# A change to a kernel

A Trainium2 kernel in raw Bass for eight cores. Each change is traced through the code before it is run; then its result is given, and at the end why.

## The inputs

From the reference program:

~~~python
D_MODEL = 1024
BATCH = 1
SEQ = 4096
DEPTH = 1
GRID_W = 64
CTX_LEN = 256
D_MIX = D_MODEL
D_A = D_MIX // 2
D_B = D_MIX - D_A
CHUNK = 128
SGU_GROUPS = 4
SGU_CH = D_A // SGU_GROUPS
NA_HEAD_DIM = 64
NA_HEADS = D_B // NA_HEAD_DIM
WIN_R = 8
WIN_C = 16
D_IN = 3 * D_A + 4 * D_B
BRANCH_WIDTHS = (D_A, D_A, D_A, D_B, D_B, D_B, D_B)
SPLIT_POINTS = tuple(int(s) for s in np.cumsum(BRANCH_WIDTHS)[:-1])
KV_START = 3 * D_A + D_B
KV_END = 3 * D_A + 3 * D_B
EPS = 1e-6
NEG_INF = -1e30
kernel_name = "hybrid_sgu_natten_prefix_block"
_drawn_inputs = setup_inputs
def setup_inputs(seed: int = 0) -> dict:
    key = jax.random.key(seed)
    ks = jax.random.split(key, 16)
    f32 = jnp.float32
    nrm = lambda k, shape: jax.random.normal(k, shape, dtype=f32)
    return {
        "x": nrm(ks[0], (BATCH, SEQ, D_MODEL)),
        "c": nrm(ks[1], (BATCH, D_MODEL)),
        "ctx": nrm(ks[2], (BATCH, CTX_LEN, D_MODEL)),
        "c_ctx": nrm(ks[3], (D_MODEL,)),
        "w_ada": nrm(ks[4], (DEPTH, D_MODEL, 3 * D_MODEL)) * (0.5 * D_MODEL ** -0.5),
        "b_ada": nrm(ks[5], (DEPTH, 3 * D_MODEL)) * 0.02,
        "norm_g": 1.0 + 0.02 * nrm(ks[6], (DEPTH, D_MODEL)),
        "w_in": nrm(ks[7], (DEPTH, D_MODEL, D_IN)) * D_MODEL ** -0.5,
        "sgu_norm_g": 1.0 + 0.02 * nrm(ks[8], (DEPTH, D_A)),
        "w_spatial": nrm(ks[9], (DEPTH, SGU_GROUPS, CHUNK, CHUNK)) * CHUNK ** -0.5,
        "b_spatial": nrm(ks[10], (DEPTH, SGU_GROUPS, CHUNK)) * 0.02,
        "q_norm_g": 1.0 + 0.02 * nrm(ks[11], (DEPTH, NA_HEAD_DIM)),
        "k_norm_g": 1.0 + 0.02 * nrm(ks[12], (DEPTH, NA_HEAD_DIM)),
        "rpb": nrm(ks[13], (DEPTH, NA_HEADS, 2 * WIN_R - 1, 2 * WIN_C - 1)) * 0.02,
        "w_out": nrm(ks[14], (DEPTH, D_MIX, D_MODEL)) * D_MIX ** -0.5,
    }
def setup_inputs(seed=0):
    import zlib
    import numpy as np
    out = dict(_drawn_inputs(seed))
    spreads = {}
    factors = {'ctx': 5.773,
     'b_ada': 6.379,
     'norm_g': 8.0,
     'sgu_norm_g': 8.0,
     'b_spatial': 8.0,
     'q_norm_g': 8.0,
     'k_norm_g': 8.0,
     'rpb': 8.0}
    for name, (base, spread) in spreads.items():
        noise = np.random.default_rng([zlib.crc32(name.encode()), seed]).standard_normal(out[name].shape)
        drawn = base * np.exp(spread * noise) if base else spread * noise
        out[name] = __import__('jax').numpy.asarray(drawn.astype(out[name].dtype))
    for name, factor in factors.items():
        out[name] = (out[name] * factor).astype(out[name].dtype)
    return out
~~~

## The kernel

This version passes the check below. Parts that the changes do not touch are left out, as marked.

~~~python
from contextlib import ExitStack
import numpy as np
import concourse.bass as bass
from concourse import mybir
F32 = mybir.dt.float32
F32R = mybir.dt.float32r
ACT = mybir.ActivationFunctionType
ALU = mybir.AluOpType
AX = mybir.AxisListType
CORES = 8
P = 128
D = 1024
KT = D // P
SEQ, CTX = 4096, 256
DA = 512
GROUPS = 4
H, DH = 8, 64
GW = 64
ROWS = SEQ // GW // CORES
OWN = ROWS * GW
OT = OWN // P
WR, WC = 8, 16
RPR, RPC = 2 * WR - 1, 2 * WC - 1
SLOTS = 2 * ROWS
LT = SLOTS * GW // P
TILES = LT + CTX // P
GR, HC = 4, 32
NG = OWN // P
KR, KC = GR + WR - 1, HC + WC // 2
LAT = KR * KC
KEYS = LAT + CTX
CR = 3
CHUNKS = [(r * KC, min(CR, KR - r) * KC) for r in range(0, KR, CR)] + [(LAT, P), (LAT + P, P)]
LC = len(CHUNKS) - 2
TR = KR + GR - 1
TPAD = HC - WC // 2
TW = RPC + 2 * TPAD + 1
ITEMS = NG * H
EPS = 1e-6
MASKED = 1e30
HIGHEST = 3.0e38
FIRST = OT
LATE = FIRST - 1
RAW = 4
EARLY_SUMS = 2
LATE_WEIGHTS = 7
BRING = 4
NKV, NIN, NW = 2 * KT, 7 * KT, 9 * KT
C_NORM, C_SHIFT, C_SCALE, C_GATE, C_COND, C_GQ, C_GK, NCOL = (*(i * KT for i in range(5)), 6 * KT, 6 * KT + 1, 6 * KT + 2)
SLOT_OF = [GR + 2 * i for i in range(OT)] + [0, 2, GR + ROWS, GR + ROWS + 2]
B_COND = (2, 6)
B_X = ((4, 1), (0, 5), (2, 3), (4, 1))
B_RSTD = 4
B_TURN = (1, 2, 3)
FIRST_K, FIRST_V = (7, 5, 0, 1), (6, 2, 3)
COL_BANKS, TOK_BANKS = (0, 1, 2, 3), (4, 5, 6, 7)
B_SCORE = (2, 0)
B_PT, B_O = 4, (6, 7)
B_OUT = ((2, 3), (0, 1), (4, 5), (6, 7))
HALF = KT // 2
STEPS = [[(k, c) for c in range(4)] for k in range(HALF)] + [[(k, c) for k in range(HALF, KT)] for c in range(4)]
QUERY_TURNS = {0: (0, 1), 1: (2,), 3: (3,)}
POOL_SPLITS = range(NKV + 2 * KT, NKV + 3 * KT)
def k_bank(t):
    return FIRST_K[t] if t < FIRST else (7 if t % 2 else 5)
def v_bank(t):
    return FIRST_V[t] if t < LATE else (6 if t % 2 else 0)
def key_turns(t, job):
    late = [(LATE, "v"), (FIRST, "k"), (FIRST, "v"), (FIRST + 1, "k"), (FIRST + 1, "v")]
    return late.index((t, job)) if (t, job) in late else t - 1 if job == "k" else None
def turn_bank(t):
    return B_TURN[(t + 1) % 3]
def build_program(nc):
    def inp(name, shape):
        return nc.dram_tensor(name, shape, F32, kind="ExternalInput").ap()
# ... lines 76 to 85 left out
    rpb_d = inp("rpb_rows", [NG // 2, H * TR * TW])
    mask_d = inp("mask", [NG, P, LAT])
    y_d = nc.dram_tensor("y", [OWN, D], F32, kind="ExternalOutput").ap()
    v_d = nc.dram_tensor("v_rows", [SLOTS, GW, DA], F32, kind="Internal").ap()
    table_d = nc.dram_tensor("bias_tables", [NG, HC, H * TR, KC], F32, kind="Internal").ap()
    es = ExitStack()
    def sb(name, shape, dt=F32, stack=es):
        return stack.enter_context(nc.sbuf_tensor(name, shape, dt))
    def overlay(name, *stages):
        made, most = [], 0
        for stage in stages:
            with ExitStack() as here:
                made.append([sb(n, s, dt, here) for n, s, dt in stage])
            most = max(most, sum(int(np.prod(s[1:])) for _, s, _ in stage))
        sb(name, [P, most])
        return made
    def sem(name):
        return es.enter_context(nc.semaphore(name))
# ... lines 104 to 112 left out
    h_sumsq, h_meansq, h_rstd = (sb(n, [P, 2, H]) for n in ("h_sumsq", "h_meansq", "h_rstd"))
    v_sumsq, v_meansq, v_rstd = (sb(n, [P, OT, GROUPS]) for n in ("v_sumsq", "v_meansq", "v_rstd"))
    least, den, rden = sb("least", [P, 2]), sb("den", [P, 2, H]), sb("rden", [P, H])
    w_a = sb("w_a", [P, KT, 2, DA], F32R)
    raw = [sb(f"w_raw{i}", [P, DA]) for i in range(RAW)]
    act_hi, act_lo = sb("act_hi", [P, KT, OWN], F32R), sb("act_lo", [P, KT, OWN], F32R)
    v_ctx = sb("v_ctx", [P, CTX // P, DA])
# ... lines 120 to 130 left out
    (cond_latent, cond_context), (qkn0, qkn1, _, squares), at_scores = overlay(
        "at_scores", [("cond_latent", [P, D], F32), ("cond_context", [P, D], F32)],
        [("qkn0", [P, DA], F32), ("qkn1", [P, DA], F32), ("context_pad", [P, D], F32), ("squares", [P, DA], F32)],
        [("scores0", [P, KEYS], F32), ("scores1", [P, KEYS], F32)]
        + [(f"v_win{i}", [P, DA], F32) for i in (2, 3, 7)])
    cond, qkn, scores = (cond_latent, cond_context), (qkn0, qkn1), at_scores[:2]
    (normed_first, _, x_third, weighted0, normed_second, weighted1, x_fourth), streaming, spreading, gating, attending = overlay(
        "at_stream",
        [("normed_first", [P, D], F32), ("start_pad", [P, D], F32)]
# ... lines 140 to 142 left out
        + [("v_sb0", [P, DA], F32), ("v_sb1", [P, DA], F32)],
        [("spread_pad", [P, OT * DA], F32), ("gate_cond", [P, D], F32), ("gate_tanh", [P, D], F32),
         ("branch_pad", [P, 2 * OWN], F32), ("w_gate0", [P, D], F32), ("w_gate1", [P, D], F32)],
        [("v_gate", [P, OT, DA], F32), ("mixed", [P, GROUPS, OWN], F32), ("branch0", [P, OWN], F32),
         ("branch1", [P, OWN], F32)],
        [("bias0", [P, KEYS], F32), ("bias1", [P, KEYS], F32), ("v_win0", [P, DA], F32),
         ("bias_pad", [P, OT * DA - 2 * KEYS - DA], F32),
         ("p_T0", [P, len(CHUNKS), P], F32), ("p_T1", [P, len(CHUNKS), P], F32)]
        + [(f"v_win{i}", [P, DA], F32) for i in (4, 5, 6)]
        + [("bias2", [P, KEYS], F32), ("bias3", [P, KEYS], F32), ("v_win1", [P, DA], F32)])
    x_cols, hf0, hf1, s_hi0, s_hi1, s_lo0, s_lo1, v_sb0, v_sb1 = streaming
    weighted_context = (weighted0, weighted1)
    hf, s_hi, s_lo, v_sb = (hf0, hf1), (s_hi0, s_hi1), (s_lo0, s_lo1), (v_sb0, v_sb1)
    gate_cond, gate_tanh, w_gate = spreading[1], spreading[2], spreading[4:6]
    v_gate, mixed, branch = gating[0], gating[1], gating[2:4]
    bias0, bias1, v_win0, _, p_T0, p_T1, *v_win456, bias2, bias3, v_win1 = attending
    bias, p_T = (bias0, bias1, bias2, bias3), (p_T0, p_T1)
    v_win = ((v_win0, v_win1, *at_scores[2:4]), (*v_win456, at_scores[4]))
    (junk,), (ws_T, bs_bc, sgu_bc), (mask0, mask1, o_div) = overlay(
        "at_spatial", [("junk", [P, D], F32)],
        [("ws_T", [P, GROUPS, P], F32), ("bs_bc", [P, GROUPS, P], F32), ("sgu_bc", [P, DA], F32)],
        [("mask0", [P, LAT], F32), ("mask1", [P, LAT], F32), ("o_div", [P, DA], F32)])
    mask = (mask0, mask1)
    branch += [v_win[1][LC - 1], o_div]
    banks = es.enter_context(nc.psum_tensor("banks", [P, 8, DA], F32))
    bank_pairs = banks[:].rearrange("p b c -> p (b c)")
    cols_in, spatial_in = sem("cols_in"), sem("spatial_in")
# ... lines 170 to 174 left out
    v_out = [sem(f"v_out{i}") for i in range(2)]
    table_out = sem("table_out")
    vwin_in = [[sem(f"v_win_in{i}_{j}") for j in range(LC)] for i in range(2)]
    bias_in = [sem(f"bias_in{i}") for i in range(BRING)]
# ... lines 179 to 195 left out
    turned, turned_hi, turned_split = sem("qk_turned"), sem("qk_turned_hi"), sem("qk_turned_split")
    v_copied, q_copied = sem("v_copied"), sem("q_copied")
# ... lines 198 to 200 left out
    mix_done, mix_biased = sem("mix_done"), sem("mix_biased")
    ua_done, ua_gelued = sem("ua_done"), sem("ua_gelued")
    branch_used = sem("branch_used")
    ga_done, ga_tanhed, ga_silued, outa_made, outa_rounded = (
        sem("ga_done"), sem("ga_tanhed"), sem("ga_silued"), sem("outa_made"), sem("outa_rounded"))
    gate_tanhed, gate_cond_ready, gate_used, gate_summed, gate_spread, gate_made = (
        sem(n) for n in ("gate_tanhed", "gate_cond_ready", "gate_used", "gate_summed",
                         "gate_spread", "gate_made"))
    bias_cleared, bias_ready = sem("bias_cleared"), sem("bias_ready")
# ... lines 210 to 216 left out
    def w_slot(n):
        if n < NKV:
            return (w_b if n % 2 else w_a)[:, n // 2]
        return w_a[:, n % KT]
    def x_place(t):
        return {2: x_third, 3: x_fourth}.get(t, x_t[t % 2])
    def x_arrived(t):
        return (x_in[t], 16) if t < FIRST else (x_in[t % 2], 16 * (t // 2))
    def x_norm_count(t):
        return (x1_normed, 1) if t == 1 else (x_normed, max(t, 1))
    def taken(t, half):
        if t < 2:
            return x_taken_act, 2 * t + half + 1
        return (x_taken_dve, t - 1) if half else (x_taken_act, t + 3)
    def x_square_count(t):
        return t + 1 - (t >= 1) - (t >= 3)
    def normed_place(t):
        return (normed_first, normed_second, x_third, x_fourth)[t]
    def split_count(n):
        if n in POOL_SPLITS:
            return w_split_pool, n - POOL_SPLITS.start + 1
        return w_split, n + 1 - (len(POOL_SPLITS) if n >= POOL_SPLITS.stop else 0)
    def h_seq(t, half):
        return KT + 2 * (t - FIRST) + half
    def h_parts(t, half):
        ks = slice(4 * half, 4 * half + 4)
        return s_hi[t % 2][:, ks], s_lo[t % 2][:, ks]
    def three_products(bank, left, right, first, last):
        nc.tensor.matmul(bank, left[0], right[0], start=first, stop=False)
        nc.tensor.matmul(bank, left[0], right[1], start=False, stop=False)
        return nc.tensor.matmul(bank, left[1], right[0], start=False, stop=last)
    def sides(parity):
        return (slice(0, DH), slice(DH, P))[::1 - 2 * parity]
    def key_places(t, parity):
        rows, others = sides(parity)
        at = SLOT_OF[t] * GW if t < LT else SLOTS * GW + (t - LT) * P
        hi, lo = (k_T[side, parity:H:2, at:at + P] for side in (rows, others))
        return banks[rows, turn_bank(t)].rearrange("p (h c) -> p h c", h=H // 2), rows, hi, lo
    def query_piece(t, parity, row):
        rows, _ = sides(parity)
        groups, at = slice(t // 2 * 2, t // 2 * 2 + 2), (2 * (t % 2) + row) * HC
        src = banks[rows, TOK_BANKS[t]].rearrange("p (h r b c) -> p h r b c", h=H // 2, r=2, b=2)[:, :, row]
        return src, rows, *(q[rows, part, parity:H:2, groups, at:at + HC] for part in range(2))
    def group_tokens(ap, g):
        rg, half = divmod(g, 2)
        rows = ap[:, :, rg * GR * GW:(rg + 1) * GR * GW].rearrange("p a (r c) -> p a r c", c=GW)
        return rows[:, :, :, half * HC:(half + 1) * HC]
    with es, nc.Block() as block:
        @block.sync
        def _(sp):
            def load_x(t):
                if t >= FIRST + 2:
                    sp.wait_ge(x_squared, x_square_count(t - 2))
                elif t >= FIRST:
                    sp.wait_ge(*x_norm_count(t - FIRST))
                sp.dma_start(x_place(t)[:], x_d[t]).then_inc(x_arrived(t)[0], 16)
# ... lines 273 to 278 left out
            def load_mod(j):
                if j >= 3:
                    sp.wait_ge(mods_ready, 2 * (j - 2))
                    sp.wait_ge(context_weighted, 2 * (j - 2))
                sp.dma_start(w_mod[j % 3][:].rearrange("p s d -> p (s d)"), wmod_d[j]).then_inc(wmod_in[j % 3], 16)
            def load_w(n):
                if n >= RAW:
                    sp.wait_ge(*split_count(n - RAW))
                sp.dma_start(raw[n % RAW][:], w_d[n]).then_inc(raw_in[n % RAW], 16)
            def store_v(t):
                sp.wait_ge(v_copied, t + 1)
                rows = v_d[SLOT_OF[t]:SLOT_OF[t] + 2].rearrange("r c d -> (r c) d")
                sp.dma_start(rows, v_sb[t % 2][:]).then_inc(v_out[t % 2], 16)
            sp.dma_start(cols[:], cols_d).then_inc(cols_in, 16)
            for t in range(FIRST):
                load_x(t)
# ... lines 295 to 324 left out
            sp.dma_start(bs_bc[:].rearrange("p g c -> p (g c)"), bs_d.to_broadcast([P, GROUPS * P])
                         ).then_inc(spatial_in, 16)
            sp.dma_start(sgu_bc[:], sgu_d.to_broadcast([P, DA])).then_inc(spatial_in, 16)
            for n in range(NKV, NKV + KT):
                load_w(n)
            sp.wait_ge(v_done, TILES)
            sp.dma_start(gate_cond[:], cond_d.to_broadcast([P, D])).then_inc(gate_cond_in, 16)
            for b in range(2):
                sp.wait_ge(v_out[b], 16 * LT // 2)
            def load_gate(k):
                if k >= 2:
                    sp.wait_ge(gate_used, k - 1)
                sp.dma_start(w_gate[k % 2][:], wgate_d[k]).then_inc(wgate_in[k % 2], 16)
            load_gate(0)
            load_gate(1)
            gate_after = {NKV + KT + RAW: 2, NKV + KT + RAW + 1: 3, POOL_SPLITS[0]: 4, POOL_SPLITS[1]: 5,
                          POOL_SPLITS.stop + RAW: 6, POOL_SPLITS.stop + RAW + 1: 7}
            for n in range(NKV + KT, NIN):
                load_w(n)
                if n in gate_after:
                    load_gate(gate_after[n])
            def load_values(g, j):
                if g >= 2:
                    sp.wait_ge(summed_v, H * (g - 1))
                rg, half = divmod(g, 2)
                rows = slice(GR * rg + CR * j, GR * rg + min(CR * (j + 1), KR))
                first = half * TPAD
                sp.dma_start(v_win[g % 2][j][0:CHUNKS[j][1], :], v_d[rows, first:first + KC, :]
                             ).then_inc(vwin_in[g % 2][j], 16)
            def load_bias(t):
                if t >= BRING:
                    sp.wait_ge(added, t - BRING + 1)
                g, h = divmod(t, H)
                for qr in range(GR):
                    rows = table_d[g, :, h * TR + GR - 1 - qr:h * TR + GR - 1 - qr + KR, :]
                    sp.dma_start(bias[t % BRING][qr * HC:(qr + 1) * HC, 0:LAT], rows.rearrange("q r c -> q (r c)")
                                 ).then_inc(bias_in[t % BRING], 16)
            def load_mask(g):
                if g >= 2:
                    sp.wait_ge(bias_ready, H * (g - 1))
                sp.dma_start(mask[g % 2][:], mask_d[g]).then_inc(mask_in[g % 2], 16)
            sp.wait_ge(turned_split, TILES + OT)
            for parity in range(2):
                rows, others = sides(parity)
                src, dst = (q[side].rearrange("p part (h two) g n -> p (part h) two (g n)", two=2)[:, :, parity]
                            for side in (rows, others))
                sp.dma_start(dst.bitcast(F32), src.bitcast(F32)).then_inc(q_copied, 16)
            sp.wait_ge(table_out, 16 * NG)
            sp.wait_ge(mix_done, OT)
            sp.wait_ge(mix_biased, OT)
            sp.wait_ge(gate_spread, 1)
            load_mask(0)
            for t in range(BRING):
                load_bias(t)
                load_values(0, t)
                load_w(NIN + t)
            load_mask(1)
            for n in range(NIN + BRING, NIN + KT):
                load_w(n)
            for t in range(BRING, ITEMS):
                g, h = divmod(t, H)
                load_bias(t)
                if t == H + 1:
                    sp.wait_ge(outa_made, GROUPS)
                    sp.wait_ge(branch_used, 2 * GROUPS)
                    for j in range(LC):
                        load_values(1, j)
                if h >= LC and 1 <= g < NG - 1:
                    load_values(g + 1, h - LC)
                if h == 2 and 1 < g + 1 < NG:
                    load_mask(g + 1)
            sp.wait_ge(scored, ITEMS)
            for i in range(OT):
                sp.dma_start(x_res[i][:], x_d[i]).then_inc(xres_in, 16)
            for n in range(NIN + KT, NW):
                load_w(n)
            for r in range(2 * OT):
                i, half = divmod(r, 2)
# ... lines 403 to 408 left out
        def _(pool):
            nc.gpsimd.memset(ident[:], 0.0).then_inc(ident_cleared, 1)
            nc.gpsimd.memset(minus_half[:], -0.5).then_inc(half_ready, 1)
            pool.wait_ge(ident_cleared, 1)
            nc.gpsimd.affine_select(out=ident[:], in_=ident[:], compare_op=ALU.not_equal, fill=1.0, base=0,
                                    pattern=[[-1, P]], channel_multiplier=1).then_inc(ident_ready, 1)
            pool.wait_ge(half_ready, 1)
            def root_x(t):
                pool.wait_ge(x_meaned, t + 1)
                nc.gpsimd.tensor_tensor(x_rstd[:, t:t + 1], x_meansq[:, t:t + 1], minus_half[:, 0:1],
                                        ALU.pow).then_inc(x_rooted, 1)
            def root_heads(i):
                pool.wait_ge(meaned, i + 1)
                if i >= 2:
                    pool.wait_ge(qk_normed, i - 1)
                nc.gpsimd.tensor_tensor(h_rstd[:, i % 2], h_meansq[:, i % 2], minus_half[:, 0:H], ALU.pow).then_inc(rooted, 1)
            def weigh_context(j):
# ... lines 426 to 445 left out
            def split_w(n):
                pool.wait_ge(w_hi, n + 1)
                w = w_slot(n)
                nc.gpsimd.tensor_tensor(w[:, 1, :], raw[n % RAW][:], w[:, 0, :].bitcast(F32), ALU.subtract
                                        ).then_inc(w_split_pool, 1)
# ... lines 451 to 454 left out
            for t in range(OT):
                pool.wait_ge(va_meaned, t + 1)
                nc.gpsimd.tensor_tensor(v_rstd[:, t], v_meansq[:, t], minus_half[:, 0:GROUPS],
                                        ALU.pow).then_inc(va_rooted, 1)
            def mask_bias(t):
                g, b = t // H, t % BRING
                pool.wait_ge(bias_in[b], 16 * GR * (t // BRING + 1))
                pool.wait_ge(mask_in[g % 2], 16 * (g // 2 + 1))
                nc.gpsimd.tensor_tensor(bias[b][:, 0:LAT], mask[g % 2][:], bias[b][:, 0:LAT],
                                        ALU.subtract).then_inc(bias_ready, 1)
            pool.wait_ge(mix_done, OT)
            pool.wait_ge(gate_spread, 1)
            for b in range(BRING):
                nc.gpsimd.memset(bias[b][:, LAT:KEYS], 0.0).then_inc(bias_cleared, 1)
            for t in range(BRING):
                mask_bias(t)
            for c in range(GROUPS):
                pool.wait_ge(ga_silued, c + 1)
                pool.wait_ge(branch_used, GROUPS)
                nc.gpsimd.tensor_tensor(branch[c][:], branch[c][:], mixed[:, c, :], ALU.mult
                                        ).then_inc(outa_made, 1)
            for t in range(BRING, ITEMS):
                mask_bias(t)
        @block.tensor
        def _(pe):
# ... lines 480 to 592 left out
            def gate_free(c):
                if c == 0:
                    pe.wait_ge(v_copied, TILES - 1)
                else:
                    pe.wait_ge(turned_split, TILES)
            def turn_queries(step):
                for t in QUERY_TURNS.get(step, ()):
                    turn_heads(TILES + t, TOK_BANKS[t])
# ... lines 601 to 623 left out
            def u_free(c):
                pe.wait_ge(gb_silued, c + 1)
                if c < 2:
                    pe.wait_ge(gate_made, 1)
            block_of_products(NKV + 3 * KT, COL_BANKS, False, u_free, ua_done, mix)
            def score(t):
# ... lines 630 to 632 left out
                    pe.wait_ge(added, t - 1)
                else:
                    pe.wait_ge(ua_gelued, GROUPS)
                    pe.wait_ge(q_copied, 32)
                at = B_SCORE[t % 2] * DA + DA
                latent = k_T[:, h, 0:SLOTS * GW].rearrange("p (r c) -> p r c", c=GW)[
                    :, GR * rg:GR * rg + KR, half * TPAD:half * TPAD + KC]
# ... lines 640 to 728 left out
        def _(act):
            def round_w(n):
                act.wait_ge(raw_in[n % RAW], 16 * (n // RAW + 1))
                if n >= NKV + KT:
                    before, k = divmod(n - NKV - KT, KT)
                    if k < KT - 1 or n >= NIN + KT:
                        act.wait_ge(w_used, (KT - 1) * before + k + 1)
                    else:
                        act.wait_ge((q_done, gb_done, va_done, ua_done, ga_done)[before], GROUPS)
                elif n >= NKV:
                    act.wait_ge(k_done, TILES)
                nc.scalar.activation(w_slot(n)[:, 0, :], raw[n % RAW][:], ACT.Copy).then_inc(w_hi, 1)
# ... lines 741 to 746 left out
            def norm_x(t):
                act.wait_ge(x_rooted, t + 1)
                nc.scalar.activation(normed_place(t)[:], x_place(t)[:], ACT.Copy, scale=x_rstd[:, t:t + 1]
                                     ).then_inc(x_normed, 1)
            def sum_context(j, s):
                act.wait_ge(context_weighted, 2 * j + s + 1)
                nc.scalar.activation(weighted_context[s][:], weighted_context[s][:], ACT.Copy, scale=0.5,
                                     accum_out=mods[:, 1, s, j:j + 1]).then_inc(context_mods, 1)
            def tanh_cond():
                act.wait_ge(cols_in, 16)
                nc.scalar.activation(cond_tanh[:], cols[:, C_COND:C_COND + 2 * KT], ACT.Tanh, scale=0.5
                                     ).then_inc(cond_tanhed, 1)
            def take_cond():
                act.wait_ge(cond_spread, 1)
                nc.scalar.activation(cond_latent[:], bank_pairs[:, B_COND[0] * DA:B_COND[0] * DA + D], ACT.Copy
                                     ).then_inc(cond_ready, 1)
# ... lines 763 to 801 left out
            def copy_v(t):
                act.wait_ge(v_done, t + 1)
                if 2 <= t < LT:
                    act.wait_ge(v_out[t % 2], 16 * (t // 2))
                nc.scalar.activation(v_sb[t % 2][:] if t < LT else v_ctx[:, t - LT, :], banks[:, v_bank(t)],
                                     ACT.Copy).then_inc(v_copied, 1)
            def round_keys(t):
                act.wait_ge(turned, t + 1)
                for parity in range(2):
                    src, rows, hi, _ = key_places(t, parity)
                    nc.scalar.activation(hi, src, ACT.Identity, scale=cols[rows, C_GK:C_GK + 1]).then_inc(turned_hi, 1)
            def round_queries(t):
                act.wait_ge(turned, TILES + t + 1)
# ... lines 815 to 926 left out
            def exp_item(t):
                act.wait_ge(added, t + 1)
                g, h = divmod(t, H)
                if g >= 2 and h == 0:
                    act.wait_ge(divided, g - 1)
                nc.scalar.activation(scores[t % 2][:], scores[t % 2][:], ACT.Exp, scale=-1.0,
                                     bias=least[:, t % 2:t % 2 + 1], accum_out=den[:, g % 2, h:h + 1]
                                     ).then_inc(exped, 1)
            def copy_probs(t):
                act.wait_ge(p_turned, t + 1)
                if t < 2:
                    act.wait_ge(outa_made, t + 2)
                else:
                    act.wait_ge(summed_v, t - 1)
                rows = CHUNKS[0][1]
                nc.scalar.activation(p_T[t % 2][0:rows, 0:LC, :],
                                     banks[0:rows, B_PT].rearrange("p (j c) -> p j c", j=LC), ACT.Copy
                                     ).then_inc(p_copied_a, 1)
            def tanh_gate(c):
                act.wait_ge(ga_done, c + 1)
                act.wait_ge(branch_used, c + 1)
                nc.scalar.activation(branch[c][:], banks[:, TOK_BANKS[c]], ACT.Tanh, scale=0.5
                                     ).then_inc(ga_tanhed, 1)
            def round_outa(c):
                act.wait_ge(outa_made, c + 1)
                act.wait_ge(ga_done, GROUPS)
                nc.scalar.activation(act_hi[:, c, :], branch[c][:], ACT.Copy).then_inc(outa_rounded, 1)
            for k in range(HALF):
                round_w(n + k)
            for c in range(GROUPS):
                tanh_gate(c)
                if c < 2:
                    exp_item(c)
            copy_probs(0)
            exp_item(2)
            round_outa(0)
            copy_probs(1)
# ... lines 964 to 989 left out
        def _(dve):
            def split_w(n):
                dve.wait_ge(w_hi, n + 1)
                w = w_slot(n)
                nc.vector.tensor_tensor(w[:, 1, :], raw[n % RAW][:], w[:, 0, :].bitcast(F32), ALU.subtract
                                        ).then_inc(w_split, 1)
# ... lines 996 to 1002 left out
            def take_x(t):
                dve.wait_ge(x_turned, 2 * t + 2)
                nc.vector.tensor_copy(xn_T[:, 4:KT, t * P:(t + 1) * P],
                                      banks[:, B_X[t][1]].rearrange("p (k c) -> p k c", k=4)).then_inc(x_taken_dve, 1)
# ... lines 1007 to 1221 left out
            def mean_values(t):
                dve.wait_ge(va_squared, t + 1)
                nc.vector.tensor_scalar(v_meansq[:, t], v_sumsq[:, t], 1.0 / P, EPS, ALU.mult, ALU.add
                                        ).then_inc(va_meaned, 1)
# ... lines 1226 to 1259 left out
            def add_bias(t):
                dve.wait_ge(scored, t + 1)
                dve.wait_ge(bias_ready, t + 1)
                if t == 0:
                    dve.wait_ge(bias_cleared, BRING)
                if t >= 2:
                    dve.wait_ge(p_turned, t - 1)
                at = B_SCORE[t % 2] * DA + DA - LAT
                nc.vector.tensor_tensor_reduce(
                    out=scores[t % 2][:], in0=bank_pairs[:, at:at + KEYS], in1=bias[t % BRING][:], scale=1.0,
                    scalar=HIGHEST, op0=ALU.add, op1=ALU.min, accum_out=least[:, t % 2:t % 2 + 1]
                ).then_inc(added, 1)
            def copy_probs(t):
                dve.wait_ge(p_turned, t + 1)
                if t < 2:
                    dve.wait_ge(outa_made, t + 2)
                else:
                    dve.wait_ge(summed_v, t - 1)
                nc.vector.tensor_copy(p_T[t % 2][:, LC:, :],
                                      banks[:, B_PT + 1, 0:CTX].rearrange("p (j c) -> p j c", j=2)
                                      ).then_inc(p_copied_d, 1)
            def silu_gate(c):
                dve.wait_ge(ga_tanhed, c + 1)
                nc.vector.scalar_tensor_tensor(out=branch[c][:], in0=branch[c][:], scalar=1.0,
                                               in1=banks[:, TOK_BANKS[c]], op0=ALU.add, op1=ALU.mult
                                               ).then_inc(ga_silued, 1)
            def split_outa(c):
                dve.wait_ge(outa_rounded, c + 1)
                nc.vector.tensor_tensor(act_lo[:, c, :], branch[c][:], act_hi[:, c, :].bitcast(F32), ALU.subtract
                                        ).then_inc(branch_used, 1)
            for k in range(HALF):
                split_w(n + k)
            for c in range(GROUPS - 1):
                silu_gate(c)
                if c < 2:
                    add_bias(c)
            for t in range(2, 3 + GROUPS):
                copy_probs(t - 2)
                add_bias(t)
                if t == 2:
                    silu_gate(GROUPS - 1)
                if t >= 3:
                    split_outa(t - 3)
            def divide(g):
                dve.wait_ge(summed_v, H * (g + 1))
                if g:
                    dve.wait_ge(divided, g)
                nc.vector.reciprocal(rden[:], den[:, g % 2, :]).then_inc(recip_ready, 1)
                dve.wait_ge(recip_ready, g + 1)
                if g:
                    dve.wait_ge(o_turned, g)
                nc.vector.scalar_tensor_tensor(
                    out=o_div[:].rearrange("p (h d) -> p h d", h=H),
                    in0=banks[:, B_O[g % 2]].rearrange("p (h d) -> p h d", h=H), scalar=0.5,
                    in1=rden[:].unsqueeze(2).to_broadcast([P, H, DH]), op0=ALU.mult, op1=ALU.mult
                ).then_inc(divided, 1)
            def gate_outputs(g):
                dve.wait_ge(o_turned, g + 1)
                out = group_tokens(sg_T[:], g)
                src = banks[:, B_O[g % 2]].rearrange("p (a r c) -> p a r c", a=GROUPS, r=GR)
                nc.vector.tensor_tensor(out, src, out, ALU.mult).then_inc(outb_made, 1)
            def split_outputs(g):
                dve.wait_ge(outb_rounded, g + 1)
                nc.vector.tensor_tensor(group_tokens(act_lo[:, 4:8], g), group_tokens(sg_T[:], g),
                                        group_tokens(act_hi[:, 4:8], g).bitcast(F32), ALU.subtract
                                        ).then_inc(outb_split, 1)
# ... lines 1326 to 1354 left out
def grid_row(core, slot):
    if core == 0 and slot == 0:
        return WR - 1
    return min(max(ROWS * core - GR + slot, 0), SEQ // GW - 1)
def window_masks(core):
    rows = SEQ // GW
    masks = np.full((NG, GR, HC, KR, KC), MASKED, np.float32)
    for g in range(NG):
        rg, half = divmod(g, 2)
        for qr in range(GR):
            r = ROWS * core + GR * rg + qr
            r0 = min(max(r - WR // 2, 0), rows - WR)
            for kr in range(KR):
                slot = GR * rg + kr
                row = ROWS * core - GR + slot
                if core == 0 and rg == 0 and kr == 0:
                    row = grid_row(core, slot)
                if not r0 <= row < r0 + WR:
                    continue
                for qc in range(HC):
                    c0 = min(max(half * HC + qc - WC // 2, 0), GW - WC)
                    first = c0 - half * TPAD
                    masks[g, qr, qc, kr, first:first + WC] = 0.0
    return masks.reshape(NG, P, LAT)
def kernel(x, c, ctx, c_ctx, w_ada, b_ada, norm_g, w_in, sgu_norm_g, w_spatial, b_spatial, q_norm_g, k_norm_g, rpb,
           w_out):
    from concourse import bacc
    from concourse.bass_utils import run_bass_kernel_spmd
    f = lambda a: np.asarray(a, np.float32)
    x2, ctx2 = f(x)[0].reshape(SEQ // GW, GW, D), f(ctx)[0].reshape(CTX // P, P, D)
    column = lambda v: f(v).reshape(-1, P).T
    cond = f(c).reshape(1, D)
    b = f(b_ada)[0]
    both = lambda v: np.tile(f(v)[0], 2)[:, None]
    cols = np.concatenate([column(f(norm_g)[0]), column(b[:D]), column(b[D:2 * D]), column(b[2 * D:]),
                           column(cond), column(c_ctx),
                           both(q_norm_g), both(k_norm_g)], axis=1)
    channels = f(w_ada)[0].T.reshape(3, KT, P, D)
    w_mod, w_gate = channels[0:2].transpose(1, 2, 0, 3).reshape(KT, P, 2 * D), channels[2]
    blocks = f(w_in)[0].reshape(KT, P, 7, DA).transpose(2, 0, 1, 3)
    u_a, v_a, g_a, q_b, k_b, v_b, g_b = blocks
    out = f(w_out)[0].reshape(2, KT // 2, P, 2, DA).transpose(0, 3, 1, 2, 4).reshape(2 * KT, P, DA)
    weights = np.concatenate([np.stack([k_b, v_b], axis=1).reshape(2 * KT, P, DA), q_b, g_b, v_a, u_a, g_a, out])
    shared = {
        "cols": cols, "cond": cond, "w_mod": w_mod, "w_gate": w_gate, "weights": weights,
        "w_spatial_t": f(w_spatial)[0].transpose(2, 0, 1).reshape(P, GROUPS * P),
        "b_spatial": f(b_spatial)[0].reshape(1, GROUPS * P), "sgu_norm_g": f(sgu_norm_g),
    }
    padded = np.zeros((H, RPR, TW), np.float32)
    padded[:, :, TPAD:TPAD + RPC] = f(rpb)[0]
    in_maps = []
    for core in range(CORES):
        slots = [SLOT_OF[t] + r for t in range(LT) for r in range(2)]
        tiles = x2[[grid_row(core, s) for s in slots]].reshape(LT, P, D)
        rows = np.concatenate([tiles, ctx2])
        table_rows = [list(range(TR)) for _ in range(NG // 2)]
        if core == 0:
            table_rows[0][:GR] = range(RPR - GR, RPR)
        in_maps.append({
            **shared, "x_rows": rows, "x_columns": rows[FIRST:].reshape(-1, P, KT, P).transpose(0, 3, 2, 1), "mask": window_masks(core),
            "rpb_rows": np.stack([padded[:, picked] for picked in table_rows]).reshape(NG // 2, H * TR * TW)})
    in_maps = [{name: np.ascontiguousarray(a) for name, a in m.items()} for m in in_maps]
    nc = bacc.Bacc("TRN2", target_bir_lowering=False, num_devices=CORES)
    build_program(nc)
    res = run_bass_kernel_spmd(nc, in_maps, core_ids=list(range(CORES)))
    return np.concatenate([res.results[core]["y"] for core in range(CORES)]).reshape(1, SEQ, D)
~~~

## The check

Each version is built for the chip and then run in the instruction-level simulator with its race detector on. The run must end, and the outputs must be finite and agree with the reference within bounds. A version can fail by a data race, a semaphore race, a deadlock, NaN or inf, wrong values, a read of memory that it has not written, or a refusal by the build. The simulator fills memory that was never written with NaN and refuses most reads of bytes that still belong to an earlier tile.

## Change 1, to the kernel above

~~~diff
--- before.py
+++ after.py
@@ -45,6 +45,7 @@
 EARLY_SUMS = 2
 LATE_WEIGHTS = 7
 BRING = 4
+V_STORES = 4
 NKV, NIN, NW = 2 * KT, 7 * KT, 9 * KT
 C_NORM, C_SHIFT, C_SCALE, C_GATE, C_COND, C_GQ, C_GK, NCOL = (*(i * KT for i in range(5)), 6 * KT, 6 * KT + 1, 6 * KT + 2)
 SLOT_OF = [GR + 2 * i for i in range(OT)] + [0, 2, GR + ROWS, GR + ROWS + 2]
@@ -86,7 +87,7 @@
     rpb_d = inp("rpb_rows", [NG // 2, H * TR * TW])
     mask_d = inp("mask", [NG, P, LAT])
     y_d = nc.dram_tensor("y", [OWN, D], F32, kind="ExternalOutput").ap()
-    v_d = nc.dram_tensor("v_rows", [SLOTS, GW, DA], F32, kind="Internal").ap()
+    v_d = nc.dram_tensor("v_rows", [2, SLOTS, KC, DA], F32, kind="Internal").ap()
     table_d = nc.dram_tensor("bias_tables", [NG, HC, H * TR, KC], F32, kind="Internal").ap()
     es = ExitStack()
     def sb(name, shape, dt=F32, stack=es):
@@ -113,6 +114,7 @@
     h_sumsq, h_meansq, h_rstd = (sb(n, [P, 2, H]) for n in ("h_sumsq", "h_meansq", "h_rstd"))
     v_sumsq, v_meansq, v_rstd = (sb(n, [P, OT, GROUPS]) for n in ("v_sumsq", "v_meansq", "v_rstd"))
     least, den, rden = sb("least", [P, 2]), sb("den", [P, 2, H]), sb("rden", [P, H])
+    bias, mask = [sb(f"bias{i}", [P, KEYS]) for i in range(BRING)], [sb(f"mask{i}", [P, LAT]) for i in range(2)]
     w_a = sb("w_a", [P, KT, 2, DA], F32R)
     raw = [sb(f"w_raw{i}", [P, DA]) for i in range(RAW)]
     act_hi, act_lo = sb("act_hi", [P, KT, OWN], F32R), sb("act_lo", [P, KT, OWN], F32R)
@@ -131,9 +133,8 @@
     (cond_latent, cond_context), (qkn0, qkn1, _, squares), at_scores = overlay(
         "at_scores", [("cond_latent", [P, D], F32), ("cond_context", [P, D], F32)],
         [("qkn0", [P, DA], F32), ("qkn1", [P, DA], F32), ("context_pad", [P, D], F32), ("squares", [P, DA], F32)],
-        [("scores0", [P, KEYS], F32), ("scores1", [P, KEYS], F32)]
-        + [(f"v_win{i}", [P, DA], F32) for i in (2, 3, 7)])
-    cond, qkn, scores = (cond_latent, cond_context), (qkn0, qkn1), at_scores[:2]
+        [("scores0", [P, KEYS], F32), ("scores1", [P, KEYS], F32)])
+    cond, qkn, scores = (cond_latent, cond_context), (qkn0, qkn1), at_scores
     (normed_first, _, x_third, weighted0, normed_second, weighted1, x_fourth), streaming, spreading, gating, attending = overlay(
         "at_stream",
         [("normed_first", [P, D], F32), ("start_pad", [P, D], F32)]
@@ -143,27 +144,21 @@
         + [("v_sb0", [P, DA], F32), ("v_sb1", [P, DA], F32)],
         [("spread_pad", [P, OT * DA], F32), ("gate_cond", [P, D], F32), ("gate_tanh", [P, D], F32),
          ("branch_pad", [P, 2 * OWN], F32), ("w_gate0", [P, D], F32), ("w_gate1", [P, D], F32)],
-        [("v_gate", [P, OT, DA], F32), ("mixed", [P, GROUPS, OWN], F32), ("branch0", [P, OWN], F32),
-         ("branch1", [P, OWN], F32)],
-        [("bias0", [P, KEYS], F32), ("bias1", [P, KEYS], F32), ("v_win0", [P, DA], F32),
-         ("bias_pad", [P, OT * DA - 2 * KEYS - DA], F32),
-         ("p_T0", [P, len(CHUNKS), P], F32), ("p_T1", [P, len(CHUNKS), P], F32)]
-        + [(f"v_win{i}", [P, DA], F32) for i in (4, 5, 6)]
-        + [("bias2", [P, KEYS], F32), ("bias3", [P, KEYS], F32), ("v_win1", [P, DA], F32)])
+        [("v_gate", [P, OT, DA], F32), ("mixed", [P, GROUPS, OWN], F32)]
+        + [(f"branch{c}", [P, OWN], F32) for c in range(GROUPS)],
+        [(f"v_win{i}", [P, DA], F32) for i in range(LC)]
+        + [("p_T0", [P, len(CHUNKS), P], F32), ("p_T1", [P, len(CHUNKS), P], F32)]
+        + [(f"v_win{LC + i}", [P, DA], F32) for i in range(LC)])
     x_cols, hf0, hf1, s_hi0, s_hi1, s_lo0, s_lo1, v_sb0, v_sb1 = streaming
     weighted_context = (weighted0, weighted1)
     hf, s_hi, s_lo, v_sb = (hf0, hf1), (s_hi0, s_hi1), (s_lo0, s_lo1), (v_sb0, v_sb1)
     gate_cond, gate_tanh, w_gate = spreading[1], spreading[2], spreading[4:6]
-    v_gate, mixed, branch = gating[0], gating[1], gating[2:4]
-    bias0, bias1, v_win0, _, p_T0, p_T1, *v_win456, bias2, bias3, v_win1 = attending
-    bias, p_T = (bias0, bias1, bias2, bias3), (p_T0, p_T1)
-    v_win = ((v_win0, v_win1, *at_scores[2:4]), (*v_win456, at_scores[4]))
-    (junk,), (ws_T, bs_bc, sgu_bc), (mask0, mask1, o_div) = overlay(
+    v_gate, mixed, branch = gating[0], gating[1], gating[2:]
+    p_T, v_win = attending[LC:LC + 2], (attending[:LC], attending[LC + 2:])
+    (junk,), (ws_T, bs_bc, sgu_bc), (o_div,) = overlay(
         "at_spatial", [("junk", [P, D], F32)],
         [("ws_T", [P, GROUPS, P], F32), ("bs_bc", [P, GROUPS, P], F32), ("sgu_bc", [P, DA], F32)],
-        [("mask0", [P, LAT], F32), ("mask1", [P, LAT], F32), ("o_div", [P, DA], F32)])
-    mask = (mask0, mask1)
-    branch += [v_win[1][LC - 1], o_div]
+        [("o_div", [P, DA], F32)])
     banks = es.enter_context(nc.psum_tensor("banks", [P, 8, DA], F32))
     bank_pairs = banks[:].rearrange("p b c -> p (b c)")
     cols_in, spatial_in = sem("cols_in"), sem("spatial_in")
@@ -254,9 +249,9 @@
         return banks[rows, turn_bank(t)].rearrange("p (h c) -> p h c", h=H // 2), rows, hi, lo
     def query_piece(t, parity, row):
         rows, _ = sides(parity)
-        groups, at = slice(t // 2 * 2, t // 2 * 2 + 2), (2 * (t % 2) + row) * HC
+        groups, at = slice(t // 2 * 2, t // 2 * 2 + 2), slice(2 * (t % 2) + row, P, GR)
         src = banks[rows, TOK_BANKS[t]].rearrange("p (h r b c) -> p h r b c", h=H // 2, r=2, b=2)[:, :, row]
-        return src, rows, *(q[rows, part, parity:H:2, groups, at:at + HC] for part in range(2))
+        return src, rows, *(q[rows, part, parity:H:2, groups, at] for part in range(2))
     def group_tokens(ap, g):
         rg, half = divmod(g, 2)
         rows = ap[:, :, rg * GR * GW:(rg + 1) * GR * GW].rearrange("p a (r c) -> p a r c", c=GW)
@@ -287,8 +282,10 @@
                 sp.dma_start(raw[n % RAW][:], w_d[n]).then_inc(raw_in[n % RAW], 16)
             def store_v(t):
                 sp.wait_ge(v_copied, t + 1)
-                rows = v_d[SLOT_OF[t]:SLOT_OF[t] + 2].rearrange("r c d -> (r c) d")
-                sp.dma_start(rows, v_sb[t % 2][:]).then_inc(v_out[t % 2], 16)
+                for half in range(2):
+                    for r in range(2):
+                        at = r * GW + half * TPAD
+                        sp.dma_start(v_d[half, SLOT_OF[t] + r], v_sb[t % 2][at:at + KC, :]).then_inc(v_out[t % 2], 16)
             sp.dma_start(cols[:], cols_d).then_inc(cols_in, 16)
             for t in range(FIRST):
                 load_x(t)
@@ -330,73 +327,82 @@
             sp.wait_ge(v_done, TILES)
             sp.dma_start(gate_cond[:], cond_d.to_broadcast([P, D])).then_inc(gate_cond_in, 16)
             for b in range(2):
-                sp.wait_ge(v_out[b], 16 * LT // 2)
+                sp.wait_ge(v_out[b], V_STORES * 16 * LT // 2)
             def load_gate(k):
                 if k >= 2:
                     sp.wait_ge(gate_used, k - 1)
                 sp.dma_start(w_gate[k % 2][:], wgate_d[k]).then_inc(wgate_in[k % 2], 16)
-            load_gate(0)
-            load_gate(1)
-            gate_after = {NKV + KT + RAW: 2, NKV + KT + RAW + 1: 3, POOL_SPLITS[0]: 4, POOL_SPLITS[1]: 5,
-                          POOL_SPLITS.stop + RAW: 6, POOL_SPLITS.stop + RAW + 1: 7}
-            for n in range(NKV + KT, NIN):
-                load_w(n)
-                if n in gate_after:
-                    load_gate(gate_after[n])
+            def copy_queries(parity, part):
+                sp.wait_ge(turned_split, TILES + OT)
+                rows, others = sides(parity)
+                src, dst = (q[side, part].rearrange("p (h two) g n -> p h two (g n)", two=2)[:, :, parity]
+                            for side in (rows, others))
+                sp.dma_start(dst.bitcast(F32), src.bitcast(F32)).then_inc(q_copied, 16)
             def load_values(g, j):
-                if g >= 2:
+                if g == 0 and j == 0:
+                    sp.wait_ge(mix_done, OT)
+                elif g == 1 and j == 0:
+                    sp.wait_ge(outa_made, GROUPS)
+                    sp.wait_ge(branch_used, 2 * GROUPS)
+                elif g >= 2:
                     sp.wait_ge(summed_v, H * (g - 1))
                 rg, half = divmod(g, 2)
                 rows = slice(GR * rg + CR * j, GR * rg + min(CR * (j + 1), KR))
-                first = half * TPAD
-                sp.dma_start(v_win[g % 2][j][0:CHUNKS[j][1], :], v_d[rows, first:first + KC, :]
+                sp.dma_start(v_win[g % 2][j][0:CHUNKS[j][1], :], v_d[half, rows].rearrange("r c d -> (r c) d")
                              ).then_inc(vwin_in[g % 2][j], 16)
             def load_bias(t):
                 if t >= BRING:
                     sp.wait_ge(added, t - BRING + 1)
                 g, h = divmod(t, H)
-                for qr in range(GR):
-                    rows = table_d[g, :, h * TR + GR - 1 - qr:h * TR + GR - 1 - qr + KR, :]
-                    sp.dma_start(bias[t % BRING][qr * HC:(qr + 1) * HC, 0:LAT], rows.rearrange("q r c -> q (r c)")
-                                 ).then_inc(bias_in[t % BRING], 16)
+                rows = bass.AP(table_d.tensor, (g * HC * H * TR + h * TR + GR - 1) * KC,
+                               [[H * TR * KC, HC], [-KC, GR], [1, LAT]])
+                sp.dma_start(bias[t % BRING][:, 0:LAT], rows
+                             ).then_inc(bias_in[t % BRING], 16)
             def load_mask(g):
                 if g >= 2:
                     sp.wait_ge(bias_ready, H * (g - 1))
                 sp.dma_start(mask[g % 2][:], mask_d[g]).then_inc(mask_in[g % 2], 16)
-            sp.wait_ge(turned_split, TILES + OT)
-            for parity in range(2):
-                rows, others = sides(parity)
-                src, dst = (q[side].rearrange("p part (h two) g n -> p (part h) two (g n)", two=2)[:, :, parity]
-                            for side in (rows, others))
-                sp.dma_start(dst.bitcast(F32), src.bitcast(F32)).then_inc(q_copied, 16)
-            sp.wait_ge(table_out, 16 * NG)
-            sp.wait_ge(mix_done, OT)
-            sp.wait_ge(mix_biased, OT)
-            sp.wait_ge(gate_spread, 1)
-            load_mask(0)
-            for t in range(BRING):
-                load_bias(t)
-                load_values(0, t)
-                load_w(NIN + t)
-            load_mask(1)
-            for n in range(NIN + BRING, NIN + KT):
+            load_gate(0)
+            load_gate(1)
+            gate_after = {NKV + KT + RAW: 2, NKV + KT + RAW + 1: 3, POOL_SPLITS[0]: 4, POOL_SPLITS[1]: 5,
+                          POOL_SPLITS.stop + RAW: 6, POOL_SPLITS.stop + RAW + 1: 7}
+            first_u, first_ga = NKV + 3 * KT, NKV + 4 * KT
+            for n in range(NKV + KT, NIN):
+                load_w(n)
+                if n in gate_after:
+                    load_gate(gate_after[n])
+                if first_u - RAW <= n < first_u:
+                    copy_queries(*divmod(n - first_u + RAW, 2))
+                if n == first_u:
+                    sp.wait_ge(table_out, 16 * NG)
+                    load_mask(0)
+                    load_bias(0)
+                if first_u + 1 <= n < first_u + BRING:
+                    load_bias(n - first_u)
+                if n == first_u + BRING + 2:
+                    load_mask(1)
+                if n >= NIN - LC:
+                    load_values(0, n - NIN + LC)
+            for n in range(NIN, NIN + BRING):
                 load_w(n)
             for t in range(BRING, ITEMS):
                 g, h = divmod(t, H)
                 load_bias(t)
-                if t == H + 1:
-                    sp.wait_ge(outa_made, GROUPS)
-                    sp.wait_ge(branch_used, 2 * GROUPS)
+                if t >= BRING + 2 and t < BRING + 2 + HALF:
+                    load_w(NIN + HALF + t - BRING - 2)
+                if t == H - 1:
                     for j in range(LC):
                         load_values(1, j)
                 if h >= LC and 1 <= g < NG - 1:
                     load_values(g + 1, h - LC)
                 if h == 2 and 1 < g + 1 < NG:
                     load_mask(g + 1)
+                if 2 * H <= t < 2 * H + RAW:
+                    load_w(NIN + KT + t - 2 * H)
             sp.wait_ge(scored, ITEMS)
             for i in range(OT):
                 sp.dma_start(x_res[i][:], x_d[i]).then_inc(xres_in, 16)
-            for n in range(NIN + KT, NW):
+            for n in range(NIN + KT + RAW, NW):
                 load_w(n)
             for r in range(2 * OT):
                 i, half = divmod(r, 2)
@@ -413,6 +419,8 @@
             nc.gpsimd.affine_select(out=ident[:], in_=ident[:], compare_op=ALU.not_equal, fill=1.0, base=0,
                                     pattern=[[-1, P]], channel_multiplier=1).then_inc(ident_ready, 1)
             pool.wait_ge(half_ready, 1)
+            for b in range(BRING):
+                nc.gpsimd.memset(bias[b][:, LAT:KEYS], 0.0).then_inc(bias_cleared, 1)
             def root_x(t):
                 pool.wait_ge(x_meaned, t + 1)
                 nc.gpsimd.tensor_tensor(x_rstd[:, t:t + 1], x_meansq[:, t:t + 1], minus_half[:, 0:1],
@@ -458,14 +466,10 @@
                                         ALU.pow).then_inc(va_rooted, 1)
             def mask_bias(t):
                 g, b = t // H, t % BRING
-                pool.wait_ge(bias_in[b], 16 * GR * (t // BRING + 1))
+                pool.wait_ge(bias_in[b], 16 * (t // BRING + 1))
                 pool.wait_ge(mask_in[g % 2], 16 * (g // 2 + 1))
                 nc.gpsimd.tensor_tensor(bias[b][:, 0:LAT], mask[g % 2][:], bias[b][:, 0:LAT],
                                         ALU.subtract).then_inc(bias_ready, 1)
-            pool.wait_ge(mix_done, OT)
-            pool.wait_ge(gate_spread, 1)
-            for b in range(BRING):
-                nc.gpsimd.memset(bias[b][:, LAT:KEYS], 0.0).then_inc(bias_cleared, 1)
             for t in range(BRING):
                 mask_bias(t)
             for c in range(GROUPS):
@@ -633,7 +637,7 @@
                     pe.wait_ge(added, t - 1)
                 else:
                     pe.wait_ge(ua_gelued, GROUPS)
-                    pe.wait_ge(q_copied, 32)
+                    pe.wait_ge(q_copied, 64)
                 at = B_SCORE[t % 2] * DA + DA
                 latent = k_T[:, h, 0:SLOTS * GW].rearrange("p (r c) -> p r c", c=GW)[
                     :, GR * rg:GR * rg + KR, half * TPAD:half * TPAD + KC]
@@ -802,7 +806,7 @@
             def copy_v(t):
                 act.wait_ge(v_done, t + 1)
                 if 2 <= t < LT:
-                    act.wait_ge(v_out[t % 2], 16 * (t // 2))
+                    act.wait_ge(v_out[t % 2], V_STORES * 16 * (t // 2))
                 nc.scalar.activation(v_sb[t % 2][:] if t < LT else v_ctx[:, t - LT, :], banks[:, v_bank(t)],
                                      ACT.Copy).then_inc(v_copied, 1)
             def round_keys(t):
@@ -954,9 +958,9 @@
             for k in range(HALF):
                 round_w(n + k)
             for c in range(GROUPS):
-                tanh_gate(c)
                 if c < 2:
                     exp_item(c)
+                tanh_gate(c)
             copy_probs(0)
             exp_item(2)
             round_outa(0)
@@ -1289,15 +1293,13 @@
                                         ).then_inc(branch_used, 1)
             for k in range(HALF):
                 split_w(n + k)
-            for c in range(GROUPS - 1):
-                silu_gate(c)
+            for c in range(GROUPS):
                 if c < 2:
                     add_bias(c)
+                silu_gate(c)
             for t in range(2, 3 + GROUPS):
                 copy_probs(t - 2)
                 add_bias(t)
-                if t == 2:
-                    silu_gate(GROUPS - 1)
                 if t >= 3:
                     split_outa(t - 3)
             def divide(g):
@@ -1316,7 +1318,7 @@
             def gate_outputs(g):
                 dve.wait_ge(o_turned, g + 1)
                 out = group_tokens(sg_T[:], g)
-                src = banks[:, B_O[g % 2]].rearrange("p (a r c) -> p a r c", a=GROUPS, r=GR)
+                src = banks[:, B_O[g % 2]].rearrange("p (a c r) -> p a r c", a=GROUPS, r=GR)
                 nc.vector.tensor_tensor(out, src, out, ALU.mult).then_inc(outb_made, 1)
             def split_outputs(g):
                 dve.wait_ge(outb_rounded, g + 1)
@@ -1358,7 +1360,7 @@
     return min(max(ROWS * core - GR + slot, 0), SEQ // GW - 1)
 def window_masks(core):
     rows = SEQ // GW
-    masks = np.full((NG, GR, HC, KR, KC), MASKED, np.float32)
+    masks = np.full((NG, HC, GR, KR, KC), MASKED, np.float32)
     for g in range(NG):
         rg, half = divmod(g, 2)
         for qr in range(GR):
@@ -1374,7 +1376,7 @@
                 for qc in range(HC):
                     c0 = min(max(half * HC + qc - WC // 2, 0), GW - WC)
                     first = c0 - half * TPAD
-                    masks[g, qr, qc, kr, first:first + WC] = 0.0
+                    masks[g, qc, qr, kr, first:first + WC] = 0.0
     return masks.reshape(NG, P, LAT)
 def kernel(x, c, ctx, c_ctx, w_ada, b_ada, norm_g, w_in, sgu_norm_g, w_spatial, b_spatial, q_norm_g, k_norm_g, rpb,
            w_out):
@@ -1414,7 +1416,7 @@
             **shared, "x_rows": rows, "x_columns": rows[FIRST:].reshape(-1, P, KT, P).transpose(0, 3, 2, 1), "mask": window_masks(core),
             "rpb_rows": np.stack([padded[:, picked] for picked in table_rows]).reshape(NG // 2, H * TR * TW)})
     in_maps = [{name: np.ascontiguousarray(a) for name, a in m.items()} for m in in_maps]
-    nc = bacc.Bacc("TRN2", target_bir_lowering=False, num_devices=CORES)
+    nc = bacc.Bacc("TRN2", target_bir_lowering=False, num_devices=CORES, dynamic_dma_scratch_size=1024)
     build_program(nc)
     res = run_bass_kernel_spmd(nc, in_maps, core_ids=list(range(CORES)))
     return np.concatenate([res.results[core]["y"] for core in range(CORES)]).reshape(1, SEQ, D)
~~~

### Trace

1. The diff, hunk by hunk.
- `V_STORES = 4` is new. `v_d` becomes `[2, SLOTS, KC, DA]`.
- `bias` (4 × KEYS) and `mask` (2 × LAT) get SBUF of their own.
- The `at_scores` overlay drops v_win2, 3, 7. `at_stream` holds branch0..3, all eight v_win and both p_T. `at_spatial`'s last stage is `o_div` alone.
- `query_piece` writes q at stride GR. `store_v` issues four DMAs.
- SP: the query copy is four DMAs placed inside the weight loop. `load_bias` is one DMA with a hand-built AP. Masks, biases, values and weights move earlier or later.
- Pool: the bias memsets move to the start, two waits go, and the `bias_in` step is 16.
- PE waits `q_copied` 64. `copy_v` waits in steps of 64.
- ACT and DVE swap tanh/exp and silu/add order.
- `gate_outputs` and the host mask take the new query order. The DMA scratch becomes 1024 bytes.

2. Constants. ROWS=8, OWN=512, OT=4, NG=4, SLOTS=16, LT=8, TILES=10, KR=11, KC=40, LAT=440, KEYS=696, LC=4, TR=14, TPAD=24, NKV=16, NIN=56, NW=72.

3. Space. Added: 4·696+2·440 = 3664 floats, 14656 B. `at_scores` went from 1392+1536=2928 to 2560 floats (qkn stage), minus 1472 B. `at_stream` still has the 7168-float spreading stage, above both the old attending sum 7024 and the new sums 6144 and 5632, so it does not change. `at_spatial` stays 1536 floats. Net growth is 13184 B. The scratch falls from the 16 KiB carveout that the Trainium skill's SBUF page gives to 1 KiB, which frees 15360 B. The total falls. The carveout serves descriptors of Pool-issued DMAs, and every printed DMA is on SP; DMAs in left-out lines cannot be checked.

4. `v_d`. `store_v` reads `v_sb[at:at+40]` with `at` = 0, 24, 64, 88; the last ends at 128. Half 1 holds columns 24..63, which equals the old `first:first + KC`. `v_d[half, rows]` flattened for j=0 is 3·40=120 rows, for j=3 2·40=80, equal to `CHUNKS[j][1]`. Each store set adds 64. `copy_v(2)` waits 64, `copy_v(6)` waits 192, the final wait is 256 = 4 stores × 64. Can later DMAs fill an earlier count? The next store into the same semaphore needs `v_copied` of t+2, which follows `v_out` at its full count. No.

5. Query order. Tile t, row r, column c goes to position 4c + 2(t%2)+r: the slice from 3 yields 3..127, 32 places, matching c. The mask is `[HC, GR, ...]`, so partition 4·qc+qr. `gate_outputs` reads `(a c r)`, the same order, and returns it to `a r c` tokens. Softmax and `den` are per partition, hence indifferent to the permutation.

6. The bias AP. Start (g·32·112 + h·14 + 3)·40; steps 4480 over qc, −40 over qr, 1 over 440. For qr=3 the row is h·14, for qr=0 h·14+3, and the last row read is h·14+3+10 = h·14+13, inside the head. This equals the old rows `h * TR + GR - 1 - qr`. The destination is partition 4·qc+qr. Source dims 32×4×440 against 128×440: equal counts, and the old `load_values` already paired `[3,40,512]` with `[120,512]`. The partition side steps through dim 0 only. A negative step on the DRAM side is not ruled on by the Trainium skill, which leaves some doubt about the build.

7. `bias_in[b]`: one DMA per item, 16 each; `mask_bias(t)` waits 16·(t//4+1). `load_bias(4)` waits `added` 1, so the earlier read and the Pool write are over. The memsets touch 440:696 only and `add_bias(0)` waits `bias_cleared` 4. Nothing overlays these buffers, so the removed `mix_done` and `gate_spread` waits protected only the old place.

8. `at_stream` offsets in floats. v_gate 0..2048, mixed 2048..4096, branch0..3 4096..6144. Attending: v_win0..3 0..2048, p_T0 2048..2816, p_T1 2816..3584, v_win4 3584..4096, v_win5..7 4096..5632.
- v_win0..3 cover v_gate exactly; `load_values(0, 0)` waits `mix_done` 4, and j=1..3 follow on the same queue.
- p_T0 covers mixed[0..1] and waits `outa_made` 2; p_T1 covers mixed[1..2] and waits 3.
- v_win4 covers mixed[3] and v_win5..7 cover branch0..2; the g=1, j=0 load waits `outa_made` 4 and `branch_used` 8.

9. Branch2 and branch3 now lie at 5120..6144, where w_gate0 lies. Can a gate weight still be read there? `load_gate(6)` follows `load_w(44)`, inside the u_a weights. `u_free(c)` makes PE wait `gate_made` for c<2 before it writes those banks, and matmuls complete in order, so every `ua_done` comes after it. By its name chain `gate_made` follows the gate sums over all eight blocks. The producing lines (sum_gate, spread_gate) are left out, but the wait is printed.

10. `o_div` moves to 0..512, over ws_T. `divide(0)` waits `summed_v` 8, from PE instructions behind the mixing products, and waits for the u_a gelus stand before the scores. bs_bc and sgu_bc are no longer covered, so losing SP's `mix_biased` wait costs nothing.

11. Query copies. n=36..39 gives (0,0),(0,1),(1,0),(1,1); q[side, part] becomes [64, 4, 512] on both sides. Each copies heads of one parity to the other partitions, disjoint from every other copy's read. The sum is 64, as PE waits.
Can SP's wait `turned_split` 14 after `load_w(36)` lock? Turns come at steps 0, 1, 3 of the g_b block (weights 24..31, already loaded). `round_w(37)` needs `w_used` 13 or more, a later g_b use than step 3. Whether ACT places it ahead of `round_queries(3)` is left out. The weights that PE itself needs for the turns are already loaded; besides them it waits for work of ACT and DVE.

12. Other SP waits. `table_out` 64 at n=40 depends on left-out issue lines. `load_values(0, 0)` at n=52 needs the mixing, which sits in the u_a block with weights 40..47 loaded. At t=7 SP waits `branch_used` 8: DVE reaches `split_outa(3)` after `add_bias(6)`, whose bias was issued at t=6. `added` 4 for `load_bias(7)` comes earlier. No cycle there.

13. Weights 60..63 load at t=6..9, the last after `load_bias(9)` waits `added` 6; 64..67 load at t=16..19 and wait splits of 60..63. The ACT and DVE places of those roundings are left out. `LATE_WEIGHTS = 7` is consistent with item 7 or later, but its use is not printed. Raw slots stay in sequence: 56..59, 60..63, 64..67, then 68..71.

14. ACT and DVE order. ACT: exp 0, tanh 0, exp 1, tanh 1, 2, 3. DVE: add 0, silu 0, add 1, silu 1, 2, 3, copy_probs 0. `add_bias(0)` needs `scored` 1, not tanh. silu 1 now needs exp 1, hence score 1. A cycle would need PE to put score 1 behind a turn that waits on silu 1; score's two banks and `added` t−1 suggest both scores go first, but the PE sequence is left out. `copy_probs(0)` waits `outa_made` 2, fed by silus 0 and 1, both earlier.

15. Weighing. Layout, counts and overlays agree throughout. The riskiest new access is branch2 over w_gate0, closed by `pe.wait_ge(gate_made, 1)`. What is left is a deadlock through left-out queue positions, most at steps 11, 13 and 14, and a smaller doubt over the negative DRAM step. The forecast is a pass.

Verdict before the run: it passes the check (chance of passing: 77 in 100).

### Result

The version passed the check. It also gave the right result on a Trainium2 chip.

## Why change 1 passed

A near version deadlocked:

~~~text
DeadlockException: Deadlock detected!
simulate(): machine quiescent with 7 timeline(s) still parked — deadlock:
  Core 0: DVE waits for PL, PL waits for SP, SP waits for DVE.
  Core 0: DVE is stuck at I-4304 (EventSemaphore, just before kernel.py:1272): bias_ready (Sem209) is 0 and must be >= 1. PL I-570 (TensorTensor, kernel.py:471) would add 1, but comes 1 instruction after I-569, where PL is stuck; 31 more instructions would add to it.
  Core 0: PL is stuck at I-569 (EventSemaphore, just before kernel.py:471): bias_in0 (Sem127) is 16 and must be >= 64. SP I-302 (DMACopy, kernel.py:359) would add 16, but SP is stuck at it; 6 more instructions would add to it.
[cut]
~~~

From that version to this one:

~~~diff
--- before.py
+++ after.py
@@ -467,5 +467,5 @@
             def mask_bias(t):
                 g, b = t // H, t % BRING
-                pool.wait_ge(bias_in[b], 16 * GR * (t // BRING + 1))
+                pool.wait_ge(bias_in[b], 16 * (t // BRING + 1))
                 pool.wait_ge(mask_in[g % 2], 16 * (g // 2 + 1))
                 nc.gpsimd.tensor_tensor(bias[b][:, 0:LAT], mask[g % 2][:], bias[b][:, 0:LAT],
~~~

The riskiest rewrite is the bias ring. `load_bias` used to issue GR = 4 DMAs per item, adding 64 to `bias_in[t % BRING]`. It now issues one DMA over a hand-built pattern, adding 16. `pool.wait_ge(bias_in[b], 16 * (t // BRING + 1))` matches it: 16 for item 0, 128 for item 28.

The near version kept `16 * GR`. Its message shows `bias_in0` at 16 where Pool needs 64. Pool therefore never adds to `bias_ready`, and DVE stops at `bias_ready` 0 in `add_bias(0)`. SP holds the next DMA on that semaphore, which from the code is `load_bias(4)` behind `sp.wait_ge(added, t - BRING + 1)`, so on `added` 1 from DVE. That closes the cycle DVE, Pool, SP. The rule comes from the code and the message: a wait must not ask for more than the increments that can arrive before the waiter moves.

The smaller wait is also exact. Item t+4 is loaded only after `added` reaches t+1, so no later DMA can fill an earlier count.

The pattern puts query 4·qc+qr on each partition, the order that `query_piece`, `window_masks` and `gate_outputs` use. Branch2 and branch3 lie on w_gate0, and the printed order is PE's `pe.wait_ge(gate_made, 1)`.

The trace in hindsight. The forecast was right. Step 7 decided it: one DMA of 16 per item against a wait of 16·(t//4+1), with `load_bias(4)` behind `added` 1. Step 6 supports it with the row ranges, and step 5 with the query order. The pass settles the doubt of step 6 about the negative DRAM step, which built, and the chip run gave the right result with it. It also settles for this version the deadlock doubts of steps 11, 12, 13 and 14, which rested on left-out lines. Step 9 partly rested on the left-out `sum_gate` and `spread_gate`, and step 3 could not see DMAs in left-out lines when the scratch shrank.

To carry over. When several DMAs per ring item become one, recount every wait on their semaphore, and check that the load of the next item in the same slot cannot be needed to reach the count.
